# A change to a kernel

A Trainium2 kernel in raw Bass. Each change is traced through the code before it is run; then its result is given, and at the end why.

## The inputs

From the reference program:

~~~python
D_MODEL = 1024
BATCH = 1
SEQ = 512
DEPTH = 4
CHUNK = 64
N_META = 16
N_MIXERS = 4
EPS = 1e-6
NEG_INF = -1e30
ROPE_BASE = 10000.0
Q_BLOCK = 128
MLA_HEADS = 8
MLA_NOPE = 128
MLA_ROPE = 64
MLA_V = 128
MLA_QK = MLA_NOPE + MLA_ROPE
MLA_Q_LORA = 384
MLA_KV_LORA = 256
HGRN_EXPAND = 128
HGRN_HEADS = D_MODEL // HGRN_EXPAND
HGRN_DK = HGRN_EXPAND
HGRN_DV = D_MODEL // HGRN_HEADS
HGRN_CHUNK = 16
S5_GROUP = 16
S5_GROUPS = D_MODEL // S5_GROUP
S5_STATE = 64
S5_DT_MIN = 1e-3
S5_DT_MAX = 1e-1
RET_HEADS = 4
RET_DK = D_MODEL // RET_HEADS
RET_DV = 2 * RET_DK
FFN_HIDDEN = 2816
CONV_WIDTH = 3
N_MLA_L = (DEPTH + 3) // 4
N_HGRN_L = (DEPTH + 2) // 4
N_S5_L = (DEPTH + 1) // 4
N_RET_L = DEPTH // 4
kernel_name = "chunk_causal_hybrid_trunk"
F32 = jnp.float32
~~~

The reference program's inputs, by name, type and shape:

~~~text
x: float32 [1, 512, 1024]
meta_tokens: float32 [16, 1024]
norm_mix_g: float32 [4, 1024]
norm_ffn_g: float32 [4, 1024]
mla_w_down: float32 [1, 1024, 704]
mla_cq_norm_g: float32 [1, 384]
mla_ckv_norm_g: float32 [1, 256]
mla_w_uq: float32 [1, 384, 1536]
mla_w_ukv: float32 [1, 256, 2048]
mla_q_head_g: float32 [1, 192]
mla_k_head_g: float32 [1, 192]
mla_w_o: float32 [1, 1024, 1024]
hgrn_w_in: float32 [1, 1024, 4096]
hgrn_lb_logits: float32 [4, 1024]
hgrn_o_norm_g: float32 [1, 128]
hgrn_w_o: float32 [1, 1024, 1024]
s5_lam_re: float32 [1, 64, 64]
s5_lam_im: float32 [1, 64, 64]
s5_log_dt: float32 [1, 64]
s5_b_re: float32 [1, 64, 64, 16]
s5_b_im: float32 [1, 64, 64, 16]
s5_c_re: float32 [1, 64, 16, 64]
s5_c_im: float32 [1, 64, 16, 64]
s5_d: float32 [1, 1024]
s5_w_glu: float32 [1, 1024, 2048]
ret_w_in: float32 [1, 1024, 6144]
ret_gn_g: float32 [1, 2048]
ret_w_o: float32 [1, 2048, 1024]
ffn_w_up: float32 [4, 1024, 5632]
ffn_conv_w: float32 [4, 3, 5632]
ffn_conv_b: float32 [4, 5632]
ffn_w_down: float32 [4, 2816, 1024]
~~~

## The kernel

This version passes the check below. Parts that the changes do not touch are left out, as marked.

~~~python
from contextlib import ExitStack
import concourse.bass as bass
from concourse import mybir
F32 = mybir.dt.float32
F32R = mybir.dt.float32r
ALU = mybir.AluOpType
ACT = mybir.ActivationFunctionType
AX = mybir.AxisListType
P = 128
D = 1024
DT = D // P
SEQ, META = 512, 16
# ... lines 13 to 23 left out
NEWTON = ["bits", "y0", "a0", "b0", "y1", "a1", "b1", "y2", "a2", "b2"]
# ... lines 25 to 43 left out
class Order:
    def __init__(self, sem, names, start=0):
        self.sem, self.names, self.start = sem, list(names), start
        self.index = {n: k for k, n in enumerate(self.names)}
        assert len(self.index) == len(self.names)
        self.at = 0
    def one(self, name):
        assert self.names[self.at] == name, (self.names[self.at], name)
        self.at = (self.at + 1) % len(self.names)
        return 1
    def step(self, name):
        self.one(name)
        return self.sem
    def done(self, name, round_=0):
        return round_ * len(self.names) + (self.start + self.index[name] + 1)
# ... lines 59 to 68 left out
def trunk(nc, a, stages):
# ... lines 70 to 74 left out
    with ctx:
        def sem(name):
            return ctx.enter_context(nc.semaphore(name))
# ... lines 78 to 153 left out
        def split_unit(pool, u0, i=0, per=0):
# ... lines 155 to 158 left out
            pool.tensor_tensor(wr[:, s, 1].rearrange("p a b -> p (a b)"), raw[:, s, :],
                               wr[:, s, 0].rearrange("p a b -> p (a b)").bitcast(F32), ALU.subtract).then_inc(lo_ready, 1)
# ... lines 161 to 181 left out
        def sums_pe(pe, g, col, srcs):
            for j, (src, rows) in enumerate(srcs):
                for q in range(4):
                    mm = pe.matmul(flat(g)[32 * q:32 * q + 32, col:col + QUARTER], ones[0:rows, 0:32],
                                   src[0:rows, q * QUARTER:(q + 1) * QUARTER],
# ... lines 187 to 197 left out
            def one(name, ins, wait=True):
                ins.then_inc(o.sem, o.one((pre, name)))
                if wait:
                    dve.wait_ge(o.sem, o.done((pre, name), r))
# ... lines 202 to 270 left out
        def tail_low_(eng, n, m, i=0):
# ... lines 272 to 275 left out
            eng.scalar_tensor_tensor(xs[:, m + 4 * i, 1], h[:, m + 4 * i], gain_of(n, m, i), xs[:, m + 4 * i, 0].bitcast(F32),
                                     ALU.mult, ALU.subtract).then_inc(tail_low.sem, tail_low.one("lo"))
# ... lines 278 to 418 left out
        def ffn_pool(pool, n, layer, u0, g0, last):
            R = layer * (KT // 2)
            with pool.Fori(0, KT // 2) as i:
                for s in range(4):
                    split_unit(pool, u0 + AHEAD + s, i, 4)
                    j = s // 2
                    if s % 2 == 1:
# ... lines 426 to 428 left out
                        pool.tensor_tensor(lo, scr[:, 3], hi.bitcast(F32), ALU.subtract)\
# ... lines 430 to 440 left out
        def mla(n, u0, g0):
# ... lines 442 to 454 left out
            small, total, inverse = misc[0:META, 192:200], misc[0:META, 200:208], misc[0:META, 208:216]
# ... lines 456 to 513 left out
            consts_in = sem("mla_consts")
# ... lines 515 to 519 left out
            l_act = Order(sem("mla_l_act"), [("square", 3), ("square", 4), ("square", 0), ("kv", "ln"), ("kv", "exp"),
                                             ("square", 1), ("square", 2), ("hi", 3), ("hi", 4), ("square", 5),
                                             ("q", "ln"), ("q", "exp"), ("hi", 0), ("hi", 1), ("hi", 2)])
# ... lines 523 to 527 left out
            p_act = Order(sem("mla_p_act"), ["sqk", "kn", "sqn", "qn", "sqr", "ln", "exp"])
# ... lines 529 to 538 left out
            m_act = Order(sem("mla_m_act"), ["exp", "copy", "hi"])
# ... lines 540 to 544 left out
            def over(s, h):
                return {"V": lambda: (v_act, h + 1), "kn": lambda: (p_act.sem, p_act.done("kn", h)),
                        "qn": lambda: (p_act.sem, p_act.done("qn", h)), "qr": lambda: (p_dve.sem, p_dve.done("rot", h)),
# ... lines 548 to 556 left out
            def pe_(pe):
# ... lines 558 to 561 left out
                def latent_sums(name, g):
                    a0, a1, _ = groups[name]
                    pe.wait_ge(l_act.sem, l_act.done(("square", a1 - 1)))
                    sums_pe(pe, g, SUMS, [(lsq[t], P) for t in range(a0, a1)]).then_inc(l_pe.sem, l_pe.one("sum" + name))
# ... lines 566 to 599 left out
                def sums(h):
                    free("SUM", h)
                    f = line("SUM", h)
                    pe.wait_ge(p_act.sem, p_act.done("sqr", h))
                    for j, (src, rows, c, start, stop) in enumerate(((sqk, P, 0, True, False), (sqkr, ROPE, 0, False, True),
                                                                     (sqn, P, QUARTER, True, False), (sqr, ROPE, QUARTER, False, True))):
                        for q in range(4):
                            mm = pe.matmul(f[32 * q:32 * q + 32, c:c + QUARTER], ones[0:rows, 0:32],
                                           src[0:rows, q * QUARTER:(q + 1) * QUARTER], start=start, stop=stop, tile_position=(0, 32 * q))
# ... lines 609 to 766 left out
            def dve_(dve):
# ... lines 768 to 774 left out
                def mean(name, g):
                    dve.wait_ge(l_pe.sem, l_pe.done("sum" + name))
                    dve.tensor_scalar(lrows[name == "q"][0], flat(g)[:, SUMS:SUMS + QUARTER], 1.0 / groups[name][2], EPS,
                                      ALU.mult, ALU.add).then_inc(l_dve.sem, l_dve.one((name, "x")))
                def root(name):
                    x, a, y, r = lrows[name == "q"]
                    new_root(dve, l_act.sem, l_act.done((name, "exp")), l_dve, [(name, s) for s in ("a", "b", "root")], x, a, y, r)
                def norm(name, g):
                    a0, a1, _ = groups[name]
                    dve.wait_ge(l_pe.sem, l_pe.done("spread" + name))
                    for t in range(a0, a1):
                        dve.scalar_tensor_tensor(halves(lat[t]), halves(lat[t]), par[:, t:t + 1], tile(g), ALU.mult, ALU.mult)\
                           .then_inc(l_dve.sem, l_dve.one(("norm", t)))
                    for t in range(a0, a1):
                        dve.wait_ge(l_act.sem, l_act.done(("hi", t)))
                        dve.tensor_tensor(split[t][1], lat[t], split[t][0].bitcast(F32), ALU.subtract)\
# ... lines 791 to 796 left out
                dve.wait_ge(consts_in, 32)
# ... lines 798 to 819 left out
                def rot(h):
                    dve.wait_ge(p_act.sem, p_act.done("sqr", h))
# ... lines 822 to 827 left out
                def newton(h):
                    new_root(dve, p_act.sem, p_act.done("exp", h), p_dve, ["a", "b", "root"], *rows_, h,
                             (p_spread.sem, p_spread.done("SPQ", h - 1)) if h else None)
                def scaled(s, h):
                    spread_, src, dst = {"kn": ("SPK", raws[h % 2][0], kn), "kr": ("SPK", krot, kr),
                                         "qn": ("SPQ", raws[h % 2][1], qn), "qr": ("SPQ", raws[h % 2][2], qr)}[s]
                    dve.wait_ge(p_spread.sem, p_spread.done(spread_, h))
                    if s == "kn":
                        dve.wait_ge(p_act.sem, p_act.done("kn", h))
                    if s == "qn":
                        dve.wait_ge(p_act.sem, p_act.done("qn", h))
                    if s == "qr":
                        dve.wait_ge(p_dve.sem, p_dve.done("rot", h))
                    dve.tensor_tensor(halves(dst[h % 2]), halves(src), pair(spread_, h), ALU.mult)\
# ... lines 842 to 846 left out
                def share(b, h):
                    K = keys(b)
                    dve.wait_ge(a_act.sem, a_act.done(f"exp{b}", h))
                    dve.reciprocal(stat[:, 8 * b + 3:8 * b + 4], stat[:, 8 * b + 2:8 * b + 3]).then_inc(a_dve.sem, a_dve.one(f"inverse{b}"))
# ... lines 851 to 853 left out
                def low(b, h):
# ... lines 855 to 857 left out
                    dve.tensor_tensor(hid[:, h, 1, q0:q0 + P], line(f"O{b}", h)[:, 0:P], hid[:, h, 0, q0:q0 + P].bitcast(F32),
                                      ALU.subtract).then_inc(o.sem, o.one(f"lo{b}"))
                def meta_softmax(h):
# ... lines 861 to 863 left out
                    dve.reduce_max(small, three, AX.X, negate=True).then_inc(m_dve.sem, m_dve.one("max"))
                    dve.wait_ge(m_dve.sem, m_dve.done("max"))
                    dve.tensor_tensor(three, three, each(small), ALU.add).then_inc(m_dve.sem, m_dve.one("less"))
                def meta_share(h):
                    three = seen.rearrange("p (a b) -> p a b", b=META)
                    each = lambda v: v.rearrange("p (a b) -> p a b", b=1).broadcast_to([META, HEADS, META])
                    dve.wait_ge(m_act.sem, m_act.done("exp"))
                    dve.tensor_reduce(total, three, AX.X, ALU.add).then_inc(m_dve.sem, m_dve.one("total"))
                    dve.wait_ge(m_dve.sem, m_dve.done("total"))
                    dve.reciprocal(inverse, total).then_inc(m_dve.sem, m_dve.one("inverse"))
                    dve.wait_ge(m_dve.sem, m_dve.done("inverse"))
                    dve.tensor_tensor(three, three, each(inverse), ALU.mult).then_inc(m_dve.sem, m_dve.one("prob"))
                def meta_low(h):
                    three = lambda v: v.rearrange("p (a b) -> p a b", b=META)
                    dve.wait_ge(m_act.sem, m_act.done("hi"))
                    dve.tensor_tensor(hid[:, 0:HEADS, 1, 0:META], three(line("OM", h)[:, 0:HEADS * META]),
                                      hid[:, 0:HEADS, 0, 0:META].bitcast(F32), ALU.subtract).then_inc(m_dve.sem, m_dve.one("lo"))
# ... lines 881 to 924 left out
            def act_(act):
                act.dma_start(tab, a["mla_tab"]).then_inc(consts_in, 16)
                act.dma_start(par[:, 0:9], a["mla_par"]).then_inc(consts_in, 16)
                act.preload_act_table_set("natural_log_exp_and_others")
                def one(o, name, out, x, func, **kw):
                    act.activation(out, x, func, **kw).then_inc(o.sem, o.one(name))
                def root(o, x, a, y, names, r=0):
                    one(o, names[0], a, x, ACT.Ln)
                    act.wait_ge(o.sem, o.done(names[0], r))
                    one(o, names[1], y, a, ACT.Exp, scale=-0.5)
                def latent_root(name):
                    act.wait_ge(l_dve.sem, l_dve.done((name, "x")))
                    x, a, y, _ = lrows[name == "q"]
                    root(l_act, x, a, y, [(name, "ln"), (name, "exp")])
# ... lines 939 to 975 left out
                def key_(h):
# ... lines 977 to 981 left out
                    one(p_act, "sqk", halves(sqk), pair("kn", h), ACT.Square)
                    one(p_act, "kn", halves(raws[h % 2][0]), pair("kn", h), ACT.Copy, scale=joint)
                def query(h):
                    act.wait_ge(p_pe.sem, p_pe.done("qn", h))
                    one(p_act, "sqn", halves(sqn), pair("qn", h), ACT.Square)
                    one(p_act, "qn", halves(raws[h % 2][1]), pair("qn", h), ACT.Copy)
                def rotary(h):
                    act.wait_ge(unit_done, uH + h + 1)
                    one(p_act, "sqr", halves(sqr)[0:ROPE], pair("qr", h)[0:ROPE], ACT.Square)
                def roots(h):
                    act.wait_ge(p_dve.sem, p_dve.done("x", h))
                    root(p_act, *rows_[0:3], ["ln", "exp"], h)
                def soft(b, h):
# ... lines 995 to 998 left out
                    one(a_act, f"exp{b}", prob[b][:, 0:K], line(f"S{b}", h)[:, 0:K], ACT.Exp, bias=stat[:, 8 * b:8 * b + 1],
# ... lines 1000 to 1022 left out
                for h in range(HEADS):
# ... lines 1024 to 1030 left out
                    if last:
                        act.wait_ge(m_dve.sem, m_dve.done("less"))
                        one(m_act, "exp", seen, seen, ACT.Exp)
                    if more:
                        key_(h + 2)
                    soft(3, h)
                    if more:
                        query(h + 2)
                        round_unit(act, uH + h + 2 + AHEAD)
                        rotary(h + 2)
                    copy(1, h)
                    high_out(0, h)
                    copy(2, h)
                    if last:
                        act.wait_ge(m_pe.sem, m_pe.done("TM"))
                        one(m_act, "copy", seen_t, line("TM", h)[0:META, 0:HEADS * META], ACT.Copy)
                    high_out(1, h)
                    high_out(2, h)
                    if last:
                        act.wait_ge(m_pe.sem, m_pe.done("OM"))
                        one(m_act, "hi", hid[:, 0:HEADS, 0, 0:META],
                            line("OM", h)[:, 0:HEADS * META].rearrange("p (a b) -> p a b", b=META), ACT.Copy)
                    if more:
                        roots(h + 2)
                    copy(3, h)
                high_out(3, HEADS - 1)
                out_act(act, n + 1, uO, gO)
            def pool_(pool):
                for u in range(u0, uO):
                    split_unit(pool, u + AHEAD)
                out_pool(pool, n + 1, uO)
            return {"pe": pe_, "dve": dve_, "act": act_, "pool": pool_}
        def hgrn(n, u0, g0):
            C, NC = 16, T // 16
            names = ("q16", "kinv", "kt16", "q32", "k32", "q64", "k64", "q128", "k128", "vfm", "gate", "qraw", "sigq",
                     "fg", "kk", "G", "E", "Ei", "Et", "graw", "sigg", "o", "sqo", "ms", "fac", "masks")
            b_ = {x: work[:, k] for k, x in enumerate(names)}
            vt = work[:, 26:28].rearrange("p a b -> p (a b)")
            kt = scr[:, 0:2].rearrange("p a b -> p (a b)")
            mk = scr[:, 2, 0:512]
            misc = scr[:, 3]
            at_ = [misc[:, 0:128], ub[:, 1, 2:130]]
            state = [misc[:, 128:256]] + [b_["ms"][:, QUARTER + k * P:QUARTER + (k + 1) * P] for k in range(QB - 1)]
            d16, d32, d64, d128 = misc[:, 256:289], misc[:, 290:306], misc[:, 306:314], misc[:, 314:318]
            lb, lb1, g_o = misc[:, 320:328], misc[:, 328:336], misc[:, 336:337]
# ... lines 1076 to 1082 stand in the diff
                     "ri'", ("O", 2), ("O", 3), "sq", "rg'", "e3'", "e4'", "Q", "i'", "g'", "N", "F", "e5'"]
            NO_TILE = ("e1", "e2", "e3", "e4", "e5", "ri", "rg", "sq", "Q", "F")
            def numbered(seq, g):
                out = []
                for s in seq:
                    head = s.rstrip("'") if isinstance(s, str) else s
                    out.append((head, isinstance(s, str) and s.endswith("'"), g))
                    g += head not in NO_TILE
                return out, g
            prologue, gX = numbered(P_SEQ, g0 + 1)
            body, gX1 = numbered(X_SEQ, gX)
            PER = gX1 - gX
            assert PER % 4 == 0
            epilogue, gO = numbered(A_SEQ, gX + PER * (HEADS - 1))
            assert gO + DT == g0 + 1 + HGRN_TILES, (gO + DT - g0 - 1)
            uO = u0 + 4 * HEADS
            UNIT_OF = {"f": 0, "q": 1, "i": 2, "g": 3}
            SPLIT = 3
            ROUNDED = {"ri": "i", "rg": "g"}
            def walk(eng, project_, attend):
                for s, _, g in prologue:
                    project_(s, 0, 0, g)
                with eng.Fori(0, HEADS - 1) as i:
                    for s, next_, g in body:
                        if next_:
                            project_(s, 1, i, g)
                        else:
                            attend(s, 0, i, g)
                for s, _, g in epilogue:
                    attend(s, HEADS - 1, 0, g)
            consts_in = sem("hgrn_consts")
# ... lines 1114 to 1121 stand in the diff
            a_dve = Order(sem("hgrn_a_dve"),
                          ["vtm", "ktm", "om", ("mk", 0), ("at", 0), ("mk", 1), ("at", 1), ("mk", 2), ("at", 2),
                           ("at", 3), "o3"] + [("f", s) for s in RSQRT[1:]] + ["gated"])
            a_act = Order(sem("hgrn_a_act"), ["vt", "sqo", "hi"])
            a_pool = Order(sem("hgrn_a_pool"), ["lo"], start=1)
            def pe_(pe):
                first_tiles_pe(pe, n, u0, g0)
                x = split_tiles(xs, range(DT))
                def proj(s, r, i, g):
                    if s in NO_TILE or s in ("f", "q") and r == 0:
                        return
                    pe.wait_ge(lo_ready, u0 + 4 * r + UNIT_OF[s] + 1 + i * 4)
                    pe.wait_ge(tile_free, g - 3 + i * PER)
                    slot = (u0 + UNIT_OF[s]) % RING
                    if r and s == "i":
                        project(pe, tile(g), slot, 0, x[:SPLIT], True, False)
                        for b in range(2, QB):
                            output(b, 0, i, g_of(("O", b), g))
                        project(pe, tile(g), slot, SPLIT, x[SPLIT:], False, True, unit_done)
                        squares(i, g)
                    else:
                        project(pe, tile(g), slot, 0, x, True, True, unit_done)
                def squares(R, g):
                    pe.wait_ge(a_act.sem, a_act.done("sqo", R))
                    sums_pe(pe, g_of(("O", QB - 1), g), SUMS, [(b_["sqo"], P)]).then_inc(a_pe.sem, a_pe.one("Q"))
                def output(b, r, i, g):
                    f = flat(g)
                    c = slice(META + b * P, META + (b + 1) * P)
                    pe.wait_ge(tile_free, g - 3 + i * PER)
                    pe.wait_ge(a_dve.sem, a_dve.done(("at", b), r + i))
                    pe.wait_ge(tile_free, g_of(("S", b - 1) if b else "OM", g) + 1 + i * PER)
                    pe.matmul(f[:, 0:P], vt[:, b * P:(b + 1) * P], at_[b % 2], start=True, stop=False)
                    pe.matmul(f[:, 0:P], state[b], b_["q128"][:, c], start=False, stop=True)\
                      .then_inc(a_pe.sem, a_pe.one(("O", b)))
                def attend(s, r, i, g):
                    if s in ("sq", "F"):
                        return
                    if s == "Q":
                        if r:
                            squares(r, g)
                        return
                    if s[0] == "O" and s != "OM":
                        if r or s[1] < 2:
                            output(s[1], r, i, g)
                        return
                    pe.wait_ge(tile_free, g - 3 + i * PER)
                    f = flat(g)
                    if s == "VK":
                        pe.wait_ge(p_dve.sem, p_dve.done("k128", r + i))
                        pe.wait_ge(p_act.sem, p_act.done("k128m", r + i))
                        pe.wait_ge(tile_free, g - 1 + i * PER)
                        for b in range(QB):
                            c = slice(META + b * P, META + (b + 1) * P)
                            pe.transpose(f[:, b * P:(b + 1) * P], b_["vfm"][:, c], ident[:])
                        for b in range(QB):
                            c = slice(META + b * P, META + (b + 1) * P)
                            mm = pe.transpose(f[:, 512 + b * P:512 + (b + 1) * P], b_["k128"][:, c], ident[:])
                    elif s == "M":
                        pe.transpose(f[0:META, 0:P], b_["vfm"][:, 0:META], ident[:])
                        pe.transpose(f[0:META, P:2 * P], b_["k128"][:, 0:META], ident[:])
                        mm = pe.matmul(f[0:META, 256:256 + META], b_["kinv"][:, 0:META], b_["q16"][:, 0:META],
                                       start=True, stop=True)
                    elif s == "OM":
                        pe.wait_ge(tile_free, g_of("M", g) + 1 + i * PER)
                        pe.matmul(f[:, 0:META], vt[0:META, 512:640], at_[1][0:META, 0:META], start=True, stop=True)
                        mm = pe.matmul(f[:, 512:640], kt[0:META, 512:640], vt[0:META, 512:640], start=True, stop=True)
                    elif s == "N":
                        pe.wait_ge(a_dve.sem, a_dve.done(("f", LAST), r + i))
                        mm = spread_pe(pe, g, root)
                    elif s[0] == "S":
                        b = s[1]
                        c = slice(META + b * P, META + (b + 1) * P)
                        for lv, (k_, q_) in enumerate((("kinv", "q16"), ("kt16", "q16"), ("k32", "q32"), ("k64", "q64"))):
                            mm = pe.matmul(f[:, lv * P:(lv + 1) * P], b_[k_][:, c], b_[q_][:, c], start=True, stop=True)
                        if b < QB - 1:
                            pe.wait_ge(tile_free, g_of("VK", g) + 1 + i * PER)
                            mm = pe.matmul(f[:, 512:640], kt[:, b * P:(b + 1) * P], vt[:, b * P:(b + 1) * P],
                                           start=True, stop=True)
                    mm.then_inc(a_pe.sem, a_pe.one(s))
                walk(pe, proj, attend)
                pe.wait_ge(a_pool.sem, a_pool.done("lo", HEADS - 1))
                out_pe(pe, uO, gO, split_tiles(hid, range(HEADS)))
            def g_of(s, g):
# ... lines 1205 to 1231 stand in the diff
                    dve.tensor_tensor(out, x, y, op).then_inc(o.sem, o.one(name))
                def v(name, count):
                    return b_[name][:, META:].rearrange("p (a b c) -> p a b c", b=2, c=count)
                def proj(s, r, i, g):
                    R = r + i
                    if s in UNIT_OF:
                        dst = {"f": "fg", "q": "qraw", "i": "vfm", "g": "graw"}[s]
# ... lines 1239 to 1244 stand in the diff
                        dve.wait_ge(p_dve.sem, p_dve.done("forget", R))
                        dve.tensor_scalar(b_["kk"], b_["fg"], -1.0, 1.0, ALU.mult, ALU.add)\
                           .then_inc(p_dve.sem, p_dve.one("k"))
                    elif s == "e2":
                        dve.wait_ge(p_act.sem, p_act.done("ln", R))
                        dve.tensor_tensor_scan(b_["G"], scan_mask, b_["fg"], 0.0, ALU.mult, ALU.add)\
                           .then_inc(p_dve.sem, p_dve.one("G"))
                        dve.wait_ge(p_dve.sem, p_dve.done("G", R))
                        Gv = b_["G"].rearrange("p (a b) -> p a b", b=C)
# ... lines 1254 to 1260 stand in the diff
                        tt(b_["kinv"], b_["kk"], b_["Ei"], ALU.mult, "kinv")
                        tt(b_["kt16"], b_["kk"], b_["Et"], ALU.mult, "kt16")
                    elif s == "e5":
                        dve.wait_ge(p_act.sem, p_act.done("sigg", R))
                        tt(b_["gate"], b_["graw"], b_["sigg"], ALU.mult, "gate")
                        dve.wait_ge(p_dve.sem, p_dve.done("gate", R))
                    elif s == "e4":
                        dve.tensor_copy(d16, b_["E"].rearrange("p (a b) -> p a b", b=C)[:, :, C - 1])\
                           .then_inc(p_dve.sem, p_dve.one("d16"))
                        dve.wait_ge(p_dve.sem, p_dve.done("d16", R))
                        pair = lambda d: d.rearrange("p (a b) -> p a b", b=2)
                        dd = [pair(d16[:, 1:33]), pair(d32), pair(d64)]
                        for name, src, dst in (("d32", dd[0], d32), ("d64", dd[1], d64), ("d128", dd[2], d128)):
                            tt(dst, src[:, :, 0], src[:, :, 1], ALU.mult, name)
                            dve.wait_ge(p_dve.sem, p_dve.done(name, R))
                        for lv, (w, src, dst) in enumerate(((16, ("q16", "kt16"), ("q32", "k32")),
                                                            (32, ("q32", "k32"), ("q64", "k64")),
                                                            (64, ("q64", "k64"), ("q128", "k128")))):
                            nb = SEQ // (2 * w)
                            if lv:
                                dve.wait_ge(p_act.sem, p_act.done(src[1], R))
                                dve.wait_ge(p_dve.sem, p_dve.done(src[1], R))
                            tt(v(dst[0], w)[:, :, 1], v(src[0], w)[:, :, 1], dd[lv][:, :, 0:1].broadcast_to([P, nb, w]),
                               ALU.mult, dst[0])
                            tt(v(dst[1], w)[:, :, 0], v(src[1], w)[:, :, 0], dd[lv][:, :, 1:2].broadcast_to([P, nb, w]),
                               ALU.mult, dst[1])
                def attend(s, r, i, g):
                    R = r + i
                    f = flat(g)
                    if s == "VK":
                        dve.wait_ge(a_act.sem, a_act.done("vt", R))
                        dve.tensor_copy(kt[:, 0:512], f[:, 512:1024]).then_inc(tile_free, 1)
                    elif s == "M":
                        dve.wait_ge(a_pe.sem, a_pe.done(s, R))
                        dve.tensor_copy(vt[0:META, 512:640], f[0:META, 0:P]).then_inc(a_dve.sem, a_dve.one("vtm"))
                        dve.tensor_copy(kt[0:META, 512:640], f[0:META, P:2 * P]).then_inc(a_dve.sem, a_dve.one("ktm"))
                        dve.tensor_tensor(at_[1][0:META, 0:META], f[0:META, 256:256 + META], b_["masks"][0:META, 0:META],
                                          ALU.mult).then_inc(tile_free, 1)
                    elif s == "OM":
                        dve.wait_ge(a_pe.sem, a_pe.done(s, R))
                        dve.tensor_copy(b_["o"][:, 0:META], f[:, 0:META]).then_inc(a_dve.sem, a_dve.one("om"))
                        dve.tensor_copy(state[0], f[:, 512:640]).then_inc(tile_free, 1)
# ... lines 1303 to 1306 left out
                        gq = g_of(("O", QB - 1), g)
                        mean_rsqrt(dve, gq, [SUMS], P, root, b_["sqo"], a_dve, "f", R, free=gq + 1 + i * PER)
                    elif s == "N":
                        dve.wait_ge(a_pe.sem, a_pe.done(s, R))
                        dve.scalar_tensor_tensor(halves(b_["o"]), halves(b_["o"]), g_o, tile(g), ALU.mult, ALU.mult)\
                           .then_inc(tile_free, 1)
                        dve.wait_ge(tile_free, g + 1 + i * PER)
                    elif s == "F":
                        dve.wait_ge(a_pool.sem, a_pool.done("lo", R) - 1)
                        tt(b_["fac"], b_["o"], b_["gate"], ALU.mult, "gated", a_dve)
                        dve.wait_ge(a_dve.sem, a_dve.done("gated", R))
                    elif s[0] == "S":
                        b = s[1]
                        dve.wait_ge(a_pe.sem, a_pe.done(s, R))
                        if b:
                            dve.wait_ge(a_dve.sem, a_dve.done(("at", b - 1), R))
                        masked = dve.tensor_tensor(mk, f[:, 0:512], b_["masks"][:, 0:512], ALU.mult)
                        if b < QB - 1:
                            masked.then_inc(a_dve.sem, a_dve.one(("mk", b)))
                            dve.wait_ge(tile_free, g_of(("S", b - 1) if b else "OM", g) + 1 + i * PER)
                            dve.scalar_tensor_tensor(state[b + 1], state[b], d128[:, b:b + 1], f[:, 512:640], ALU.mult, ALU.add)\
                               .then_inc(tile_free, 1)
                            dve.wait_ge(a_dve.sem, a_dve.done(("mk", b), R))
                        else:
                            masked.then_inc(tile_free, 1)
                            dve.wait_ge(tile_free, g + 1 + i * PER)
                        dve.tensor_reduce(at_[b % 2], mk.rearrange("p (l t) -> p t l", t=P), AX.X, ALU.add)\
                           .then_inc(a_dve.sem, a_dve.one(("at", b)))
                    else:
                        b = s[1]
                        c = slice(META + b * P, META + (b + 1) * P)
                        dve.wait_ge(a_pe.sem, a_pe.done(s, R))
                        out = dve.tensor_copy(b_["o"][:, c], f[:, 0:P])
                        if b < QB - 1:
                            out.then_inc(tile_free, 1)
                        else:
                            out.then_inc(a_dve.sem, a_dve.one("o3"))
                walk(dve, proj, attend)
                out_dve(dve, n + 1, uO, gO)
            def act_(act):
                last_stage_over(act, n)
# ... lines 1348 to 1355 stand in the diff
                    return b_[name][:, META:].rearrange("p (a b c) -> p a b c", b=2, c=count)
                def proj(s, r, i, g):
                    R = r + i
                    unit = ROUNDED[s] if r and s in ROUNDED else None if r and s in ROUNDED.values() else s
                    if unit in UNIT_OF:
                        round_unit(act, u0 + 4 * r + UNIT_OF[unit] + AHEAD, i, 4)
                    if s in ("f", "q", "g"):
# ... lines 1363 to 1371 stand in the diff
                    elif s == "e2":
                        act.wait_ge(p_dve.sem, p_dve.done("tail", R))
                        f(b_["E"], b_["G"], ACT.Exp, "E")
                        f(b_["Ei"], b_["G"], ACT.Exp, "Ei", scale=-1.0)
                        f(b_["Et"], b_["Et"], ACT.Exp, "Et")
                    elif s == "e4":
                        act.wait_ge(p_dve.sem, p_dve.done("kt16", R))
                        for w, src, dst in ((16, ("q16", "kt16"), ("q32", "k32")), (32, ("q32", "k32"), ("q64", "k64")),
                                            (64, ("q64", "k64"), ("q128", "k128"))):
                            if w > 16:
                                act.wait_ge(p_dve.sem, p_dve.done(src[1], R))
                                act.wait_ge(p_act.sem, p_act.done(src[1], R))
                            f(v(dst[0], w)[:, :, 0], v(src[0], w)[:, :, 0], ACT.Copy, dst[0])
                            f(v(dst[1], w)[:, :, 1], v(src[1], w)[:, :, 1], ACT.Copy, dst[1])
                        f(b_["k128"][:, 0:META], b_["kt16"][:, 0:META], ACT.Copy, "k128m")
                def attend(s, r, i, g):
                    R = r + i
                    if s == "VK":
                        act.wait_ge(a_pe.sem, a_pe.done(s, R))
                        f(vt[:, 0:512], flat(g)[:, 0:512], ACT.Copy, "vt", a_act)
                    elif s == "sq":
                        act.wait_ge(a_dve.sem, a_dve.done("o3", R))
                        f(b_["sqo"], b_["o"], ACT.Square, "sqo", a_act)
                    elif s == "F":
                        act.wait_ge(a_dve.sem, a_dve.done("gated", R))
                        hi = hid[:, bass.ds(R, 1), 0].rearrange("p a b -> p (a b)")
                        f(hi, b_["fac"], ACT.Copy, "hi", a_act)
                walk(act, proj, attend)
                out_act(act, n + 1, uO, gO)
            def pool_(pool):
                pool.sem_inc(a_pool.sem, 1)
                def proj(s, r, i, g):
                    unit = ROUNDED[s] if r and s in ROUNDED else None if r and s in ROUNDED.values() else s
                    if unit in UNIT_OF:
                        split_unit(pool, u0 + 4 * r + UNIT_OF[unit] + AHEAD, i, 4)
                def attend(s, r, i, g):
                    if s == "F":
                        pool.wait_ge(a_act.sem, a_act.done("hi", r + i))
                        hi = hid[:, bass.ds(r + i, 1), 0].rearrange("p a b -> p (a b)")
                        lo = hid[:, bass.ds(r + i, 1), 1].rearrange("p a b -> p (a b)")
                        pool.tensor_tensor(lo, b_["fac"], hi.bitcast(F32), ALU.subtract)\
# ... lines 1413 to 1416 left out
        def s5(n, u0, g0):
# ... lines 1418 to 1421 left out
            Q = 4
# ... lines 1423 to 1470 left out
            SETUP = [("dt", x) for x in EXP] + ["x"] + [("mag", x) for x in EXP] + \
                ["ang", "turns", "int", "ra", "rb", "clamp", "s2", "cs", "are", "aim", "nim", "are1", "m1", "m2", "num_re",
# ... lines 1473 to 1478 left out
            c_dve = Order(sem("s5_c_dve"), SETUP)
            c_act = Order(sem("s5_c_act"), ["sin", "sinh"])
            c_pool = Order(sem("s5_c_pool"), ["fz0", "fz1", "dz0", "dz1", "ez00", "ez01", "ez10", "ez11", "kz0", "kz1", "rz0", "rz1"])
            prep_f = Order(sem("s5_prep_f"), ["fa0", "fa1", "fb0", "fb1", "f0", "f1"])
            prep = Order(sem("s5_prep"), ["ea0", "ea1", "eb0", "eb1", "e0", "e1"])
# ... lines 1484 to 1493 left out
            def pe_(pe):
# ... lines 1495 to 1505 left out
                def lags(t):
                    pe.wait_ge(prep.sem, prep.done("e1", t))
# ... lines 1508 to 1574 left out
            def setup_dve(dve):
                def did(name, ins):
                    ins.then_inc(c_dve.sem, c_dve.one(name))
                    dve.wait_ge(c_dve.sem, c_dve.done(name))
                def tt(name, out, x, y, op):
                    did(name, dve.tensor_tensor(out, x, y, op))
                def ts(name, out, x, s1, s2, op1, op2):
                    did(name, dve.tensor_scalar(out, x, s1, s2, op1, *([op2] if op2 else [])))
                def stt(name, out, x, s, y, op1, op2):
                    did(name, dve.scalar_tensor_tensor(out, x, s, y, op1, op2))
                def exp(v, out, x):
                    ts((v, "k"), kk, x, LOG2E, ROUND, ALU.mult, ALU.add)
                    ts((v, "int"), kk, kk, ROUND, None, ALU.subtract, None)
# ... lines 1588 to 1600 left out
                exp("dt", dt, ldt)
                tt("x", t1, lre, dt, ALU.mult)
                exp("mag", mag, t1)
                tt("ang", ang, lim, dt, ALU.mult)
                ts("turns", kk, ang, 1.0 / TWO_PI, ROUND, ALU.mult, ALU.add)
                ts("int", kk, kk, ROUND, None, ALU.subtract, None)
# ... lines 1607 to 1609 left out
                dve.wait_ge(c_act.sem, c_act.done("sinh"))
                tt("s2", cs, sh, sh, ALU.mult)
# ... lines 1612 to 1615 left out
                ts("are1", are, pre[:, 1], 1.0, None, ALU.subtract, None)
                tt("m1", zre, are, lre, ALU.mult)
                tt("m2", t0, t1, lim, ALU.mult)
# ... lines 1619 to 1621 left out
                tt("num_im", zim, zim, t0, ALU.subtract)
# ... lines 1623 to 1625 left out
                did("rden", dve.reciprocal(t0, t0))
# ... lines 1627 to 1633 left out
                tt("p2r", pre[:, 2], t0, t1, ALU.subtract)
# ... lines 1635 to 1639 left out
                tt(("p4", "r"), pre[:, 3:5], tw[0][:, 0:2], tw[1][:, 0:2], ALU.subtract)
                tt(("p4", "i"), pni[:, 3:5], tw[2][:, 0:2], tw[3][:, 0:2], ALU.add)
                ts("pnr", pnr, pre, -1.0, None, ALU.mult, None)
                for k in range(2):
# ... lines 1644 to 1646 left out
                    tt((f"sq{k}", "c"), cs, t0, t1, ALU.subtract)
# ... lines 1648 to 1661 left out
                tt(("f", "im"), fim, tw[2], tw[3], ALU.subtract)
                tt(("f", "ni"), fni, tw[3], tw[2], ALU.subtract)
            SHARE = {0: PIECES[0:3], 1: PIECES[3:5], 2: PIECES[5:7], 3: PIECES[7:9], 4: PIECES[9:11], 5: PIECES[11:12]}
            def setup_turns(dve, m):
                for lv, k in SHARE.get(m, ()):
# ... lines 1667 to 1671 left out
                    c0, s0, c1, s1 = Tc[:, a_, 0:N], Ts[:, a_, 0:N], Tc[:, a_, at_:at_ + N], Ts[:, a_, at_:at_ + N]
                    ops = ((c1, c0, cN, ALU.mult), (t, s0, sN, ALU.mult), (c1, c1, t, ALU.subtract),
                           (s1, s0, cN, ALU.mult), (t, c0, sN, ALU.mult), (s1, s1, t, ALU.add))
                    for x, (out, in0, in1, op) in enumerate(ops):
                        dve.tensor_tensor(out, in0, in1, op).then_inc(c_dve.sem, c_dve.one(("T", lv, k, x)))
                        if x in (1, 2, 4, 5):
                            dve.wait_ge(c_dve.sem, c_dve.done(("T", lv, k, x)))
            def by_pair_and_power():
# ... lines 1680 to 1683 left out
                def matrix(eng, o, t, dst, k, src, tables, names, half_a, half_b):
                    size = Q * k * 16
                    part = lambda x, c: x[:, c * size:(c + 1) * size].rearrange("p (q m s) -> p q m s", q=Q, m=k)
                    for name, out, c, src_c, tab in ((names[0], half_a, 0, 0, tables[0]), (names[1], half_a, 1, 1, tables[1]),
                                                     (names[2], half_b, 0, 1, tables[2]), (names[3], half_b, 1, 0, tables[3])):
                        eng.tensor_tensor(part(out, c), by_pair(src, t, src_c, k), by_power(tab, t, k), ALU.mult)\
# ... lines 1690 to 1692 left out
                    for g in range(2):
                        rows = slice(S5P * g, S5P * (g + 1))
                        eng.tensor_tensor(dst[rows].rearrange("p c q m s -> p (c q m) s")[:, :, 16 * g:16 * g + 16],
# ... lines 1696 to 1699 left out
            def dve_(dve):
                norm_dve(dve, n, g0, scr[:, 0, 32:])
                def one(o, name, ins):
                    ins.then_inc(o.sem, o.one(name))
                def output_matrix(t):
# ... lines 1705 to 1707 left out
                    src = lambda c: c_in[:, c, Q * t:Q * (t + 1)].rearrange("p q (m s) -> p q m s", m=1)\
# ... lines 1709 to 1711 left out
                    one(prep, "ea0", dve.tensor_tensor(part(half_a, 0), src(0), tab(0), ALU.mult))
                    neg = pnr[:, :, Q * t:Q * (t + 1)].rearrange("p m (q s) -> p q m s", s=1).broadcast_to([P, Q, powers, 16])
                    one(prep, "ea1", dve.tensor_tensor(part(half_a, 1), src(1), neg, ALU.mult))
                    one(prep, "eb0", dve.tensor_tensor(part(half_b, 0), src(1), tab(1), ALU.mult))
                    one(prep, "eb1", dve.tensor_tensor(part(half_b, 1), src(0), tab(1), ALU.mult))
                def output_sums(t):
# ... lines 1718 to 1727 left out
                    dve.wait_ge(prep.sem, prep.done("e1", t))
# ... lines 1729 to 1740 left out
                def low(t):
                    dve.wait_ge(g_act.sem, g_act.done(("hi", t)))
                    dve.tensor_tensor(hid[:, t, 1], gel, hid[:, t, 0].bitcast(F32), ALU.subtract)\
# ... lines 1744 to 1753 left out
                def scans(t, between):
# ... lines 1755 to 1758 left out
                    one(o, "wi", dve.tensor_tensor(turned[:, im], turned[:, im], crossed[:, re], ALU.subtract))
# ... lines 1760 to 1812 left out
            def setup_act(act):
                act.wait_ge(c_dve.sem, c_dve.done("clamp"))
                act.activation(sn, ang, ACT.Sin).then_inc(c_act.sem, c_act.one("sin"))
                act.activation(sh, ang, ACT.Sin, scale=0.5).then_inc(c_act.sem, c_act.one("sinh"))
            def load_lam(act):
                act.dma_start(ub[:, 0, 2:2 + 3 * NPAIR], a["s5_lam"]).then_inc(lam_in, 16)
            def act_(act):
# ... lines 1820 to 1884 left out
                for m in range(DT):
# ... lines 1886 to 1889 left out
                    act.activation(halves(work[:, 8 + m % 2]), tile(gO + 2 * m + 1), ACT.Sigmoid).then_inc(o_act, 1)
# ... lines 1891 to 1893 left out
            def pool_(pool):
# ... lines 1895 to 1912 left out
                pool.wait_ge(c_dve.sem, c_dve.done(("f", "ni")))
# ... lines 1914 to 1925 left out
        def ret(n, u0, g0):
# ... lines 1927 to 1979 left out
            consts_in, tab_in = sem("ret_consts"), sem("ret_tab")
            p_dve = Order(sem("ret_p_dve"), [c + x for c in "qk" for x in ("c", "d", "1", "a", "b", "2")])
            p_act = Order(sem("ret_p_act"), [f"silu{t}" for t in range(4)])
# ... lines 1983 to 1985 left out
            a_dve = Order(sem("ret_a_dve"), ["SM", "S0", "S2"] + [f"o{t}" for t in range(4)] + ["s0", "s1", "s2"] +
# ... lines 1987 to 1990 left out
            def pe_(pe):
# ... lines 1992 to 2004 left out
                def attend(s, r, i, g, seq):
# ... lines 2006 to 2039 left out
                    elif s == "MEAN":
                        pe.wait_ge(a_dve.sem, a_dve.done("s2", R))
# ... lines 2042 to 2059 left out
            def dve_(dve):
                norm_dve(dve, n, g0)
                def one(order, name, ins):
                    ins.then_inc(order.sem, order.one(name))
                def rope(c, out, r):
# ... lines 2065 to 2068 left out
                    one(p_dve, c + "1", dve.tensor_tensor(out[0], rc, rd, ALU.subtract))
# ... lines 2070 to 2074 left out
                def proj(s, r, i, u, g):
                    R = r + i
                    dst = {"q0": ra, "q1": rb, "k0": ra, "k1": rb}.get(s)
                    if dst is None:
                        dst = (vfm if s[0] == "v" else gate)[int(s[1])]
# ... lines 2080 to 2082 left out
                    dve.tensor_tensor(halves(dst), tile(g), halves(rstd[:]), ALU.mult).then_inc(tile_free, 1)
# ... lines 2084 to 2089 left out
                def attend(s, r, i, g, seq):
# ... lines 2091 to 2116 left out
                    elif s == "MEAN":
                        dve.tensor_scalar(halves(mu), tile(g), 1.0 / RDV, None, ALU.mult).then_inc(tile_free, 1)
                        dve.wait_ge(tile_free, g + 1 + i * PER)
                        for t in range(4):
                            one(a_dve, f"d{t}", dve.tensor_tensor(o[t], o[t], mu, ALU.subtract))
# ... lines 2122 to 2131 left out
                def finish(dve, R, g, i):
                    dve.wait_ge(p_act.sem, p_act.done("silu3", R))
# ... lines 2134 to 2168 left out
                dve.wait_ge(consts_in, 32)
                walk(dve, proj_, attend, out_)
            def act_(act):
                last_stage_over(act, n)
                act.dma_start(mask, a["ret_mask"]).then_inc(consts_in, 16)
                act.dma_start(gn, a["ret_gn"]).then_inc(consts_in, 16)
                act.dma_start(tab, a["ret_tab"][0]).then_inc(tab_in, 16)
                def f(out, x, func, name, order=a_act, **kw):
                    act.activation(out, x, func, **kw).then_inc(order.sem, order.one(name))
                def proj(s, r, i, u, g):
                    round_unit(act, u + AHEAD, i, 16)
                    if s[0] == "g":
                        t = int(s[1])
                        act.wait_ge(tile_free, g + 1 + i * PER)
                        f(gate[t], gate[t], ACT.Silu, f"silu{t}", p_act)
# ... lines 2184 to 2212 left out
            def pool_(pool):
                def lows(R):
                    for t in range(4):
                        pool.wait_ge(a_act.sem, a_act.done(f"hi{t}", R))
                        pool.tensor_tensor(hid[:, t, 1], o[t], hid[:, t, 0].bitcast(F32), ALU.subtract)\
# ... lines 2218 to 2472 left out
~~~

## The check

Each version is built for the chip and then run in the instruction-level simulator with its race detector on. The run must end, and the outputs must be finite and agree with the reference within bounds. A version can fail by a data race, a semaphore race, a deadlock, NaN or inf, wrong values, a read of memory that it has not written, or a refusal by the build. The simulator fills memory that was never written with NaN and refuses most reads of bytes that still belong to an earlier tile.

## Change 1, to the kernel above

~~~diff
--- before.py
+++ after.py
@@ -1076,7 +1076,7 @@
             lg, le, lm, ls = misc[:, 340:372], misc[:, 372:404], misc[:, 404:412], misc[:, 412:420]
             scan_mask = ub[:, 0, 2:]
             root = b_["ms"][:, 0:QUARTER]
-            P_SEQ = ["f", "e1", "e2", "q", "e3", "i", "e4", "g", "e5"]
+            P_SEQ = ["f", "q", "e1", "e2", "e3", "i", "e4", "g", "e5"]
             A_SEQ = ["VK", "M", "OM", ("S", 0), ("S", 1), ("O", 0), ("S", 2), ("O", 1), ("S", 3), ("O", 2), ("O", 3),
                      "sq", "Q", "N", "F"]
             X_SEQ = ["VK", "M", "f'", "OM", ("S", 0), "e1'", "e2'", "q'", ("S", 1), ("O", 0), ("S", 2), ("O", 1), ("S", 3),
@@ -1114,8 +1114,9 @@
             c_dve = Order(sem("hgrn_c_dve"), ["m1", "m2", "max", "sub0", "sub1", "sub2", "sub3", "s1", "s2", "sum", "rec",
                                               "lb", "lb1"])
             c_act = Order(sem("hgrn_c_act"), ["exp"])
-            p_act = Order(sem("hgrn_p_act"), ["sigf", "ln", "E", "Ei", "Et", "sigq", "q32", "k32", "q64", "k64",
+            p_act = Order(sem("hgrn_p_act"), ["sigf", "ln", "E", "Ei", "Et", "q32", "k32", "q64", "k64",
                                               "q128", "k128", "k128m", "sigg"])
+            p_sig = Order(sem("hgrn_p_sig"), ["sigq"])
             p_dve = Order(sem("hgrn_p_dve"), ["forget", "k", "G", "tail", "q", "q16", "kinv", "kt16",
                                               "d16", "d32", "d64", "d128", "q32", "k32", "q64", "k64", "q128", "k128", "gate"])
             a_pe = Order(sem("hgrn_a_pe"), [s for s in A_SEQ if s not in ("sq", "F")])
@@ -1205,27 +1206,28 @@
                 seq = epilogue if g >= gX + PER * (HEADS - 1) else body
                 return [x for t, next_, x in seq if t == s and not next_][0]
             def dve_(dve):
-                dve.wait_ge(consts_in, 48)
-                L4 = [lg[:, 8 * k:8 * k + 8] for k in range(4)]
-                E4 = [le[:, 8 * k:8 * k + 8] for k in range(4)]
-                def small(name, a0, a1, op, out):
-                    dve.tensor_tensor(out, a0, a1, op).then_inc(c_dve.sem, c_dve.one(name))
-                    dve.wait_ge(c_dve.sem, c_dve.done(name))
-                small("m1", L4[0], L4[1], ALU.max, lm)
-                small("m2", lm, L4[2], ALU.max, lm)
-                small("max", lm, L4[3], ALU.max, lm)
-                for k in range(4):
-                    small(f"sub{k}", L4[k], lm, ALU.subtract, L4[k])
-                dve.wait_ge(c_act.sem, c_act.done("exp"))
-                small("s1", E4[0], E4[1], ALU.add, ls)
-                small("s2", ls, E4[2], ALU.add, ls)
-                small("sum", ls, E4[3], ALU.add, ls)
-                dve.reciprocal(ls, ls).then_inc(c_dve.sem, c_dve.one("rec"))
-                dve.wait_ge(c_dve.sem, c_dve.done("rec"))
-                small("lb", E4[1], ls, ALU.mult, lb)
-                dve.tensor_scalar(lb1, lb, -1.0, 1.0, ALU.mult, ALU.add).then_inc(c_dve.sem, c_dve.one("lb1"))
-                dve.wait_ge(c_dve.sem, c_dve.done("lb1"))
                 norm_dve(dve, n, g0)
+                def bounds():
+                    dve.wait_ge(consts_in, 48)
+                    L4 = [lg[:, 8 * k:8 * k + 8] for k in range(4)]
+                    E4 = [le[:, 8 * k:8 * k + 8] for k in range(4)]
+                    def small(name, a0, a1, op, out):
+                        dve.tensor_tensor(out, a0, a1, op).then_inc(c_dve.sem, c_dve.one(name))
+                        dve.wait_ge(c_dve.sem, c_dve.done(name))
+                    small("m1", L4[0], L4[1], ALU.max, lm)
+                    small("m2", lm, L4[2], ALU.max, lm)
+                    small("max", lm, L4[3], ALU.max, lm)
+                    for k in range(4):
+                        small(f"sub{k}", L4[k], lm, ALU.subtract, L4[k])
+                    dve.wait_ge(c_act.sem, c_act.done("exp"))
+                    small("s1", E4[0], E4[1], ALU.add, ls)
+                    small("s2", ls, E4[2], ALU.add, ls)
+                    small("sum", ls, E4[3], ALU.add, ls)
+                    dve.reciprocal(ls, ls).then_inc(c_dve.sem, c_dve.one("rec"))
+                    dve.wait_ge(c_dve.sem, c_dve.done("rec"))
+                    small("lb", E4[1], ls, ALU.mult, lb)
+                    dve.tensor_scalar(lb1, lb, -1.0, 1.0, ALU.mult, ALU.add).then_inc(c_dve.sem, c_dve.one("lb1"))
+                    dve.wait_ge(c_dve.sem, c_dve.done("lb1"))
                 def step(o, name, r):
                     return o.done(name, r)
                 def tt(out, x, y, op, name, o=p_dve):
@@ -1239,6 +1241,8 @@
                         dve.wait_ge(unit_done, u0 + 4 * r + UNIT_OF[s] + 1 + i * 4)
                         dve.tensor_tensor(halves(b_[dst]), tile(g), halves(rstd[:]), ALU.mult).then_inc(tile_free, 1)
                     elif s == "e1":
+                        if not r:
+                            bounds()
                         dve.wait_ge(p_act.sem, p_act.done("sigf", R))
                         dve.tensor_scalar(b_["fg"], b_["fg"], lb1[:, bass.ds(R, 1)], lb[:, bass.ds(R, 1)], ALU.mult, ALU.add)\
                            .then_inc(p_dve.sem, p_dve.one("forget"))
@@ -1254,7 +1258,7 @@
                         tt(b_["Et"].rearrange("p (a b) -> p a b", b=C), Gv[:, :, C - 1:C].broadcast_to([P, NC, C]), Gv,
                            ALU.subtract, "tail")
                     elif s == "e3":
-                        dve.wait_ge(p_act.sem, p_act.done("sigq", R))
+                        dve.wait_ge(p_sig.sem, p_sig.done("sigq", R))
                         tt(b_["qraw"], b_["qraw"], b_["sigq"], ALU.mult, "q")
                         dve.wait_ge(p_dve.sem, p_dve.done("q", R))
                         tt(b_["q16"], b_["qraw"], b_["E"], ALU.mult, "q16")
@@ -1348,8 +1352,6 @@
                 act.dma_start(b_["masks"][:, 0:512], a["hgrn_masks"]).then_inc(consts_in, 16)
                 act.dma_start(scan_mask, a["hgrn_scan"]).then_inc(consts_in, 16)
                 act.dma_start(misc[:, 336:372], a["hgrn_par"]).then_inc(consts_in, 16)
-                act.wait_ge(c_dve.sem, c_dve.done("sub3"))
-                act.activation(le, lg, ACT.Exp).then_inc(c_act.sem, c_act.one("exp"))
                 def f(out, x, func, name, o=p_act, **kw):
                     act.activation(out, x, func, **kw).then_inc(o.sem, o.one(name))
                 def v(name, count):
@@ -1363,9 +1365,12 @@
                         act.wait_ge(tile_free, g + 1 + i * PER)
                         src = {"f": "fg", "q": "qraw", "g": "graw"}[s]
                         dst = {"f": "fg", "q": "sigq", "g": "sigg"}[s]
-                        f(b_[dst], b_[src], ACT.Sigmoid, "sig" + s)
-                        if s == "f":
+                        f(b_[dst], b_[src], ACT.Sigmoid, "sig" + s, p_sig if s == "q" else p_act)
+                        if s == ("f" if r else "q"):
                             act.preload_act_table_set("natural_log_exp_and_others")
+                        if s == "q" and not r:
+                            act.wait_ge(c_dve.sem, c_dve.done("sub3"))
+                            act.activation(le, lg, ACT.Exp).then_inc(c_act.sem, c_act.one("exp"))
                     elif s == "e1":
                         act.wait_ge(p_dve.sem, p_dve.done("k", R))
                         f(b_["fg"], b_["fg"], ACT.Ln, "ln")
~~~

### Trace

1. Hunks in order.
   - P_SEQ: prologue "q" moves ahead of "e1" and "e2".
   - Orders: "sigq" leaves `p_act` (13 names to 12) and gets its own `p_sig`, a new semaphore with one name.
   - `dve_`: the lower-bound setup becomes `bounds()`, and `norm_dve` now runs first.
   - e1 on the Vector engine: calls `bounds()` when `r` is 0.
   - e3 on the Vector engine: waits on `p_sig` instead of `p_act`.
   - `act_` head: the wait for "sub3" and the Exp leave it.
   - `act_` f/q/g: the sigmoid of q counts on `p_sig`; the table preload follows q in the prologue and f in the body; the moved wait and Exp follow q in the prologue.

2. Does the new P_SEQ shift tiles? `numbered` adds 1 only for heads outside NO_TILE, and e1 to e5 are all in it. So f = g0+1, q = g0+2, i = g0+3, g = g0+4 before and after. gX, PER and the epilogue are unchanged. PE skips f and q for r = 0 (`s in ("f", "q") and r == 0`), so its issue order stays the same. The Vector engine still raises `tile_free` for f, then q, then i, then g. Units f, q, i, g keep their order in `round_unit` and `split_unit`.

3. Do the Order assertions hold? ACT prologue on `p_act`: sigf, ln, E, Ei, Et, then q32, k32, q64, k64, q128, k128, k128m, then sigg. That is the new list of 12, and it wraps to 0. The body visits f', e1', e2', q', e4', g' and issues the same 12, with sigq on `p_sig`. `p_sig` has length 1, so `at` returns to 0 each time and `done("sigq", R)` is R + 1: 1 in the prologue, 2 on the first trip, 8 on the last (R = 7). The trace-time checks pass.

4. Can the moved setup deadlock? The Vector engine does norm, f and q, then enters `bounds()`: consts_in 48, m1 to sub3, then the wait for "exp". ACT issues its three DMAs, sigmoid f (`tile_free` g0+2), sigmoid q (`tile_free` g0+3), then waits for "sub3". Both `tile_free` counts are raised before the Vector engine enters `bounds()`, and "sub3" comes before its wait for exp. No cycle appears. `bounds()` is traced once, since only the prologue has r = 0, so the `c_dve` names run once in order.

5. Does the removed early `consts_in` wait expose norm or the f/q products? These products write work rows 13 (fg) and 11 (qraw), while the DMAs fill masks, `scan_mask` and misc[336:372]. The norm's default scratch is in lines left out. In the passing version it ran after those loads without spoiling masks, `scan_mask` or `g_o`, so an overlap is possible only with the spent lg to ls columns; this stays undecided. `lb` and `lb1` are now written in `bounds()` before their first read in e1, behind `done("lb1")`.

6. Table sets: in the prologue two Sigmoids, then the preload, Exp, Ln and the exponentials of e2. In the body, Sigmoid f, preload, Ln, exponentials, then Sigmoid q. Operands are unchanged, so no legality question arises.

7. Which waits went away with the change in e3? The old line was `dve.wait_ge(p_act.sem, p_act.done("sigq", R))`. In the old list sigq had index 5, so in round 0 it waited for 6. The counts before it are sigf 1, ln 2, E 3, Ei 4, Et 5. The old wait therefore also covered E, Ei and Et.
   The new wait is `p_sig.done("sigq", 0)` = 1, which says nothing about `p_act`.

8. Does e3 need those three? Its lines are `tt(b_["q16"], b_["qraw"], b_["E"], ...)`, `tt(b_["kinv"], b_["kk"], b_["Ei"], ...)` and `tt(b_["kt16"], b_["kk"], b_["Et"], ...)`. All three buffers are written by ACT in e2: `f(b_["E"], b_["G"], ACT.Exp, "E")`, then Ei, then Et in place. The other waits in e3 are `p_dve.done("q", R)`, the Vector engine's own. The e3 branch is printed in full between the diff and the kernel, so no unseen wait closes this.

9. Prologue by hand, R = 0. ACT issues sigmoid q (`p_sig` = 1 once it is done) before it even waits for "sub3", hence long before Ln and E. The Vector engine in e1 waits for sigf, makes forget and k; in e2 it waits for ln (`p_act` = 2), scans G, waits for it and issues "tail" into Et. In e3 the `p_sig` wait is already met; it multiplies q, waits for its own result and issues q16, which reads E.
   Meanwhile ACT waits for "tail" and only then starts E, Ei and Et. By the Trainium skill's ScalarE page each such Exp over about 528 columns costs several hundred ns, and Et is the third. Nothing orders Vector reads of E, Ei and Et after these writes. The Vector engine's last `p_act` wait reached 2, while E needs 3, Ei 4 and Et 5.

10. Does anything else order them? The e4 waits on the Vector engine come after e3. ACT's e4 wait for "kt16" orders ACT after the Vector engine, the wrong direction. PE is not involved. In the body, q' follows e2' in ACT's strict FIFO, so sigq comes later than Et there; the prologue has no such cover.

11. Which symptom is first? E, Ei and Et are rows of the shared `work` buffer, and whether earlier stages left finite data there is in lines left out. Stale or NaN values could follow. The unordered write and read of E itself is certain on every schedule, though, and the race detector is on. The same holds for Et, where "tail" data is read against the in-place Exp.

12. Forecast: the first failure is expected to be an unordered pair between ACT's Exp into E (then Ei, Et) and the Vector engine's q16, kinv and kt16 reads in the prologue's e3. Reading unwritten bytes or wrong values rank behind it, and the norm scratch of step 5 is only a possibility.

Verdict before the run: it fails with a data race (chance of passing: 3 in 100).

### Result

The version failed with a data race.

~~~text
RaceCondition: Single-core race (core 0)
READ(work_64) without proper synchronization with prior op WRITE(work_64) which is Activation instruction #384, but this READ is only synchronized with Activation instructions through #383.
Prior Instruction I-16265 : ACT Activation wait:S[hgrn_p_dve]>=4 out=[dt.float32@work_64_set+8448:[[14784, 128], [1, 528]]] in=[dt.float32@work_64_set+7920:[[14784, 128], [1, 528]], 0, 1, 0] func=ActivationFunctionType.Exp  update:S[hgrn_p_act]++1
Current Instruction I-12824 : DVE TensorTensor wait:S[hgrn_p_dve]>=5 out=[dt.float32@work_64_set:[[14784, 128], [1, 528]]] in=[dt.float32@work_64_set+5808:[[14784, 128], [1, 528]], dt.float32@work_64_set+8448:[[14784, 128], [1, 528]]] op=AluOpType.mult  update:S[hgrn_p_dve]++1
~~~

## Trying a fix

Steps 7 to 9 found this fault. ACT's Exp waits for `hgrn_p_dve` 4 ("tail") and writes E at 8448 = 16 * 528; the Vector q16 product waits for 5 ("q") and reads it. Ei and Et lack the same cover. The repair restores an e3 wait for "Et".

~~~diff
--- before.py
+++ after.py
@@ -1262,4 +1262,5 @@
                         tt(b_["qraw"], b_["qraw"], b_["sigq"], ALU.mult, "q")
                         dve.wait_ge(p_dve.sem, p_dve.done("q", R))
+                        dve.wait_ge(p_act.sem, p_act.done("Et", R))
                         tt(b_["q16"], b_["qraw"], b_["E"], ALU.mult, "q16")
                         tt(b_["kinv"], b_["kk"], b_["Ei"], ALU.mult, "kinv")
~~~

"Et" is the fifth name, so the new wait asks for 12R + 5 and covers E, Ei and Et. ACT's next increment, q32, follows its wait for kt16, which the Vector engine issues after this wait, so the count cannot race. ACT reaches Et after "tail" alone, so no cycle forms. The remaining risk is the moved norm and its left-out scratch against the constant loads; the run got past bounds(), which makes that unlikely. Chance of passing: 90 in 100.

The patched version passed the check.

The pass confirms that the race is cured and the moves of "q" and `bounds()` hold in the simulator; the patched version was not run on a chip. The "12R + 5" given before the patched run is false: `p_act` has 13 names, so the wait asks for 13R + 5. It holds q16 until Et, giving up q16's overlap with Ei and Et; the old wait did too. No other printed place needs mending.

## Why change 1 failed

A cross-engine read needs a wait that covers the write. The rule comes from the message and from the Trainium skill's architecture page, which calls unsynchronised concurrent access a real hazard. Before the change, sigq followed the three Exps on one counter, so e3's wait for it covered them too. A chip could read stale or half-written E, Ei and Et (not run).

The trace in hindsight. The forecast was right, by the right cause. Steps 7 to 9 decided it.

Step 1 is false: "13 names to 12"; the old list holds 14 and the new one 13. Step 3 is false: "the new list of 12" and "the same 12"; its own enumeration, sigf to sigg, counts 13. The wrap it concludes still holds.

Step 5's doubt about the norm scratch rested on left-out lines. The patched version keeps the moved `norm_dve` and `bounds()`, so the simulator pass clears it there. It also bears out step 4's finding of no cycle. Whether step 11's rows held stale or NaN data is not settled by the results.

To carry over. When a name leaves a counting semaphore for its own, or its producer moves earlier, list which earlier increments the old threshold also covered, and check that each access after that wait which relied on one of them is still ordered by some other wait, in the prologue as well as the loop. One wait may cover several buffers, as the one for "Et" does here.
